# A change to a kernel

A Trainium2 kernel in raw Bass. Each change is traced through the code before it is run; then its result is given, and at the end why.

## The inputs

From the reference program:

~~~python
D_MODEL = 1024
BATCH = 1
SEQ = 256
DEPTH = 2
N_HEADS = 16
QK_NOPE_DIM = 64
QK_ROPE_DIM = 32
QK_DIM = QK_NOPE_DIM + QK_ROPE_DIM
V_HEAD_DIM = 64
Q_LORA_RANK = 384
KV_LORA_RANK = 256
ROPE_THETA = 10000.0
Q_BLOCK = 128
HYENA_WIDTH = 1024
HYENA_ORDER = 2
SHORT_CONV_WIDTH = 3
FILTER_EMB_DIM = 33
FILTER_HIDDEN = 64
DECAY_TARGET = 1e-2
FAST_DECAY_PCT = 0.3
SLOW_DECAY_PCT = 1.5
N_EXPERTS = 16
EC_CAPACITY_FACTOR = 2
EXPERT_FF = 1408
N_BRANCHES = 2
RMS_EPS = 1e-6
COL_Q = 0
COL_KV = COL_Q + Q_LORA_RANK
COL_KROPE = COL_KV + KV_LORA_RANK
COL_HYENA = COL_KROPE + QK_ROPE_DIM
COL_GATE = COL_HYENA + (HYENA_ORDER + 1) * HYENA_WIDTH
IN_COLS = COL_GATE + N_BRANCHES * D_MODEL
kernel_name = "hybrid_mla_hyena_ec_moe_encoder"
~~~

The reference program's inputs, by name, type and shape:

~~~text
x: float32 [1, 256, 1024]
norm1_w: float32 [2, 1024]
w_in: float32 [2, 1024, 5792]
q_a_norm_w: float32 [2, 384]
w_q_b: float32 [2, 384, 1536]
kv_a_norm_w: float32 [2, 256]
w_kv_b: float32 [2, 256, 2048]
q_norm_w: float32 [2, 96]
k_norm_w: float32 [2, 96]
short_conv_w: float32 [2, 3, 3072]
short_conv_b: float32 [2, 3072]
filt_w1: float32 [2, 33, 64]
filt_b1: float32 [2, 64]
filt_freq1: float32 [2, 64]
filt_w2: float32 [2, 64, 64]
filt_b2: float32 [2, 64]
filt_freq2: float32 [2, 64]
filt_w3: float32 [2, 64, 2048]
filt_skip: float32 [2, 2, 1024]
w_attn_branch: float32 [2, 1024, 1024]
w_hyena_branch: float32 [2, 1024, 1024]
w_out: float32 [2, 1024, 1024]
norm2_w: float32 [2, 1024]
router_w: float32 [2, 1024, 16]
expert_w_gate: float32 [2, 16, 1024, 1408]
expert_w_up: float32 [2, 16, 1024, 1408]
expert_w_down: float32 [2, 16, 1408, 1024]
~~~

## The kernel

This version passes the check below. Parts that the changes do not touch are left out, as marked.

~~~python
from contextlib import ExitStack
import concourse.bass as bass
from concourse import mybir
F32 = mybir.dt.float32
ALU = mybir.AluOpType
ACT = mybir.ActivationFunctionType
AX = mybir.AxisListType
ds = bass.ds
P = 128
D, S, DEPTH = 1024, 256, 2
SB, DB = S // P, D // P
NH, NOPE, ROPE, VD = 16, 64, 32, 64
QK = NOPE + ROPE
HALF = ROPE // 2
QR, KVR = 384, 256
LAT = QR + ROPE + KVR
QB, KVB = QR // P, KVR // P
E, FF = 16, 1408
CAP = 2 * S // E
GROUP = P // CAP
NG = E // GROUP
CT = P // CAP
FB = 3
FT = FB * P
NF_TILES = FF // P
TILES = [[FB * j + b for j in range(CT) if FB * j + b < NF_TILES] for b in range(FB)]
QW = [min(FT, FF - FT * j) for j in range(CT)]
# ... lines 28 to 34 stand in the diff
UNIT = DB * 512
NU, RING, RING_UNITS = 17, 5, 14
SLOT_AT = (0, 4096, 9856, 13952, 18176)
SLOT = DB * FF
M1AT = 8192
M2AT = M1AT + DB * LAT
IA = DB + 1
UP_TAIL = 5
A_COLS = IA * FF
GBU = 2 * SLOT - A_COLS
SPARE = 3584
REGION = 12 * 1024 + SPARE + DB * S + 3072
SCR = NF_TILES * D + A_COLS - REGION
# ... lines 48 to 52 left out
C_ID = 0
# ... lines 54 to 57 left out
C_EPS = C_ONES + 1
C_SUM = C_EPS + 1
C_F = C_SUM + E
# ... lines 61 to 63 left out
C_N = C_TRI + P
# ... lines 65 to 71 left out
V_CW = V_KVA + KVB
# ... lines 73 to 76 left out
W_N2, W_RT = 0, DB
EP = 32
W_N = DB + DB * EP
def build(nc, x, vecs, fvecs, qkw_in, consts_in, decay_in, w_lat, w_q_b, units_in,
          filt12, filt3, w_ga, w_gbu, w_down, w_down_last, out):
    with ExitStack() as ctx:
# ... lines 83 to 92 left out
        xnT_t = sb("xnT", DB * S)
        uT_t = region[:, REGION:REGION + 24 * S]
        late = sb("late", FT + 80)
        cst = sb("consts", C_N)
        vec = sb("vec", V_N)
        fvec = sb("fvec", W_N)
        qkw = sb("qkw", 2 * QK)
        small = sb("small", 344)
        ps_t = ctx.enter_context(nc.psum_tensor("ps", [P, 8, 512], F32))
        def bank(b, n=512, off=0, rows=P, row0=0):
            return ps_t[row0:row0 + rows, b, off:off + n]
        ident = cst[:, C_ID:C_ID + P]
        x3 = xt[:, :].rearrange("p (b d) -> p b d", b=SB)
        xnT = xnT_t[:, :].rearrange("p (i s) -> p i s", i=DB)
        xn2 = xnT_t[:, :].rearrange("p (b d) -> p b d", b=SB)
        uT = uT_t[:, :].rearrange("p (c s) -> p c s", s=S)
        aT = aT_t[:, :].rearrange("p (i s) -> p i s", s=S)
# ... lines 110 to 112 left out
        k0 = SB * NH * QK
        k4 = R[:, k0:2 * k0].rearrange("p (b h c) -> p b h c", b=SB, h=NH)
        v_t = R[:, 2 * k0:2 * k0 + SB * D].rearrange("p (b c) -> p b c", b=SB)
# ... lines 116 to 138 left out
        mT = uT_t[:, 2048:4096].rearrange("p (i s) -> p i s", s=S)
        xs = uT_t[:, SCR:SCR + 1024].rearrange("p (i c) -> p i c", i=DB)
        o_sb = uT_t[:, SCR + 1024:SCR + 2048]
        gsel = uT_t[:, SCR + 2048:SCR + 2304].rearrange("p (b c) -> p b c", b=SB)
        gselT = uT_t[:, SCR + 2304:SCR + 2560]
        sil = uT_t[:, SCR + 2560:SCR + 2560 + FT]
        hid_e = sil
        pick = uT_t[:, SCR + 2560 + FT:SCR + 2816 + FT].rearrange("p (b c) -> p b c", b=SB)
        hT = late[:, 0:FT]
        lgT = o_sb[:, 0:S]
        work = o_sb[0:E, S:2 * S]
        picked = o_sb[:, 2 * S:2 * S + SB * E]
        top8 = late[0:E, FT:FT + 8]
        aff = late[:, FT + 16:FT + 16 + SB * E].rearrange("p (b e) -> p b e", b=SB)
        pos = late[:, FT + 48:FT + 48 + SB * E].rearrange("p (b e) -> p b e", b=SB)
        ones = cst[:, C_ONES:C_ONES + 1]
        n1 = small[:, 0:4]
# ... lines 156 to 164 left out
        n2 = small[:, 278:282]
        lmax = small[:, 282:286]
        kt = small[:, 286:288]
        n2b = small[:, 336:338]
# ... lines 169 to 183 left out
        def unit8(n):
            return unit(n).rearrange("p (i c) -> p i c", i=DB)
        wkv = unit(0).rearrange("p (i c) -> p i c", i=KVB)
        wg_a = (ring[:, GBU:2 * SLOT], region[:, NF_TILES * D:NF_TILES * D + A_COLS])
        wg = [[a[:, i * FF:(i + 1) * FF] for i in range(DB)] for a in wg_a]
        wgbu = ring[:, 0:GBU]
        wu = [[a[:, DB * FF:A_COLS]] + [ring[:, i * FF:(i + 1) * FF] for i in range(DB - 1)] for a in wg_a]
        wd = R[:, 0:NF_TILES * D].rearrange("p (r d) -> p r d", r=NF_TILES)
        wd_last = R[:, 0:NF_TILES * D].rearrange("p (c r d) -> p c r d", c=2, r=NF_TILES)
        names = """one_dve consts_in dft_in vec_in fvec_in qkw_in filt_in decay_in wqb_in wgbu_in wga_third_in wu_tail_in out_done
        norm1_rms r_dve r2_dve xT_psum xw_dve xw_act r_psum xnT_dve lat_psum lat_rms lat_ready latT_psum latT_dve latT_act
        filt_psum arg_dve sin_act q_psum q_act kv_psum kv_dve ksq_act qkss_dve qkrms_act qw_pool kw_pool rqk_dve qkr_pool qkw_scaled qk_ready
        proj_psum conv_act conv_dve
        qkT_psum qkT_act score_psum max_dve exp_act p_dve pT_psum pT_dve pv_psum oT_act
# ... lines 198 to 204 stand in the diff
        s = {n: sem(n) for n in names}
        x_in = [sem(f"x_in{t}") for t in range(SB)]
        wlat_in = [sem(f"wlat_in{k}") for k in range(2)]
        wd_in = [sem(f"wd_in{b}") for b in range(3)]
        wga_in = [sem(f"wga_in{i}") for i in range(2)]
# ... lines 210 to 213 left out
        def _(sp):
            for L in range(DEPTH):
                def unit_is_used(n):
                    if n == 0:
                        sp.wait_ge(s["kv_psum"], (L + 1) * 8)
                    elif n < 7:
                        sp.wait_ge(s["proj_psum"], L * 24 + 4 * n)
                    elif n < 11:
                        sp.wait_ge(s["gate_psum"], L * 8 + (4 if n < 9 else 8))
# ... lines 223 to 229 stand in the diff
                else:
                    sp.wait_ge(s["post_dve"], L * 4 + FREE)
                    sp.dma_start(vec[:, :], vecs[L]).then_inc(s["vec_in"], 16)
                sp.wait_ge(s["up_done"], L * E + FREE)
                for k in range(2):
                    cols = slice(DB * LAT // 2 * k, DB * LAT // 2 * (k + 1))
                    sp.dma_start(ring[:, M1AT + cols.start:M1AT + cols.stop], w_lat[L, :, cols]).then_inc(wlat_in[k], 16)
                sp.dma_start(unit(1), units_in[L, 1]).then_inc(unit_in[unit_slot(1)], 16)
                sp.dma_start(m2, w_q_b[L].rearrange("(i p) c -> p i c", p=P)).then_inc(s["wqb_in"], 16)
                sp.dma_start(unit(0), units_in[L, 0]).then_inc(unit_in[unit_slot(0)], 16)
                sp.dma_start(qkw[:, :], qkw_in[ds(L, 1), :].to_broadcast([P, 2 * QK])).then_inc(s["qkw_in"], 16)
                if L == 0:
                    sp.dma_start(cst[:, C_F:C_N], consts_in[:, C_F:C_N]).then_inc(s["dft_in"], 16)
                sp.wait_ge(s["xs_dve"], L * NG * 2 + FREE)
                sp.dma_start(fvec[:, :], fvecs[L]).then_inc(s["fvec_in"], 16)
                def load_gate_a(e):
                    sp.dma_start(wg_a[e % 2], w_ga[L * E + e]).then_inc(wga_in[e % 2], 16)
                def load_gate_b_up(e):
                    sp.dma_start(wgbu, w_gbu[L * E + e]).then_inc(s["wgbu_in"], 16)
                def load_gate_a_first(cols):
                    sp.dma_start(wg_a[0][:, cols], w_ga[L * E, :, cols]).then_inc(wga_in[0], 16)
                def load_gate_a_second(c0, c1):
                    cols = slice(c0 - NF_TILES * D, c1 - NF_TILES * D)
                    sp.dma_start(region[:, c0:c1], w_ga[L * E + 1, :, cols]).then_inc(wga_in[1], 16)
                def load_gate_a_third(cols, arrived):
                    sp.dma_start(wg_a[0][:, cols], w_ga[L * E + 2, :, cols]).then_inc(arrived, 16)
                def load_gate_b_up_last(e):
                    for cols, arrived in ((slice(0, (UP_TAIL - 1) * FF), "wgbu_in"), (slice((UP_TAIL - 1) * FF, GBU), "wu_tail_in")):
                        sp.dma_start(wgbu[:, cols], w_gbu[L * E + e, :, cols]).then_inc(s[arrived], 16)
                def load_down(e):
                    sp.dma_start(R[:, 0:NF_TILES * D], w_down[L * E + e]).then_inc(wd_in[0], 16)
                def load_down_block(e, b, arrived):
                    cols = slice(CT * D * b, CT * D * b + len(TILES[b]) * D)
                    sp.dma_start(R[:, cols], w_down[L * E + e, :, cols]).then_inc(arrived, 16)
# ... lines 264 to 269 left out
                for k, (reader, count) in enumerate((("prod_dve", 2), ("prod_dve", 4), ("prod_dve", 4))):
                    sp.wait_ge(s[reader], L * 4 + count)
# ... lines 272 to 274 left out
                load_gate_a_first(slice(UNIT, A_COLS))
                unit_is_used(11)
                unit_is_used(12)
                sp.wait_ge(s["merged_dve"], L * 8 + 3)
                load_gate_b_up(0)
                sp.wait_ge(s["merged_dve"], L * 8 + 6)
                load_gate_a_second(12 * 1024, 12 * 1024 + SPARE)
                unit_is_used(13)
                load_gate_a_first(slice(0, UNIT))
                for b in range(FB):
                    unit_is_used(RING_UNITS + b)
                    load_down_block(0, b, wd_in[0])
                    if b == 0:
                        sp.wait_ge(s["merged_dve"], (L + 1) * 8)
# ... lines 289 to 295 stand in the diff
                        sp.wait_ge(s["gate_h"], L * E + 1)
                        load_gate_a_third(slice(0, 4 * FF), s["wga_third_in"])
                        sp.wait_ge(s["gate_a"], L * E + 1)
                        load_gate_a_third(slice(4 * FF, A_COLS), wga_in[0])
# ... lines 300 to 310 stand in the diff
                    else:
                        for b, (c0, c1) in enumerate(((0, NF_TILES), (NF_TILES, 2 * NF_TILES - 3), (2 * NF_TILES - 3, 2 * NF_TILES))):
                            cols = slice(c0 * HW, c1 * HW)
                            sp.dma_start(R[:, cols], w_down_last[L, :, cols]).then_inc(wd_in[b], 16)
            for k, (rows, cols) in enumerate(((slice(0, S), slice(0, HW)), (slice(0, P), slice(HW, D)), (slice(P, S), slice(HW, D)))):
                sp.wait_ge(s["x_dve"], DEPTH * E * 4 + X_FREE - 2 + k)
                sp.dma_start(out[0, rows, cols].rearrange("(b p) d -> p b d", p=P),
                             x3[:, rows.start // P:rows.stop // P, cols]).then_inc(s["out_done"], 16)
            sp.wait_ge(s["out_done"], 48)
        @block.gpsimd
        def _(pool):
            for L in range(DEPTH):
# ... lines 323 to 334 left out
                pool.drain()
# ... lines 336 to 343 left out
                for it in range(4):
                    pool.wait_ge(s["habs_act"], L * 4 + it + 1)
                    nc.gpsimd.tensor_tensor(habs[:, 0:HW], habs[:, 0:HW], habs[:, HW:2 * HW],
                                            ALU.add).then_inc(s["habs_pool"], 1)
        @block.tensor
        def _(pe):
            mm = nc.tensor.matmul
            tp = nc.tensor.transpose
            def unit_arrived(L, n):
                if n >= RING_UNITS:
                    pe.wait_ge(late_in[n - RING_UNITS], 16 * (L + 1))
                else:
                    pe.wait_ge(unit_in[unit_slot(n)], 16 * (L * UNITS_IN_SLOT[unit_slot(n)] + n // RING + 1))
            for n in ("gate_done", "up_done", "o_psum"):
                pe.sem_inc(s[n], FREE)
            for L in range(DEPTH):
                pe.wait_ge(s["consts_in"], 16)
# ... lines 361 to 420 left out
                pe.wait_ge(s["dft_in"], 16)
                pe.wait_ge(s["filt_in"], 48 * (L + 1))
                mm(bank(7, S), w12[0:33, 0:P], cst[0:33, C_FEAT:C_FEAT + S],
                   start=True, stop=True).then_inc(s["filt_psum"], 1)
                pe.wait_ge(s["wqb_in"], 16 * (L + 1))
                pe.wait_ge(s["latT_dve"], 2 * (L + 1))
                pe.wait_ge(s["latT_act"], L + 1)
                for g in range(6):
# ... lines 429 to 435 left out
                    if g == 1:
                        pe.wait_ge(s["consts_in"], 16)
                        pe.wait_ge(s["sin_act"], 2 * L + 1)
                        mm(bank(7, S), w12[:, 64:64 + P], h1T, start=True, stop=True).then_inc(s["filt_psum"], 1)
# ... lines 440 to 578 left out
                def branch(i, g):
# ... lines 580 to 587 left out
                    elif g == 0:
                        pe.wait_ge(s["merged_dve"], L * 8 + i - 1)
# ... lines 590 to 632 left out
                from_spectrum(3)
                branch(1, 0)
                branch(0, 1)
                branch(1, 1)
# ... lines 637 to 685 stand in the diff
                m.then_inc(s["leftT_psum"], 1)
                pe.wait_ge(s["dft_in"], 16)
                pe.wait_ge(s["picked_dve"], L + 1)
                tri = cst[:, C_TRI:C_TRI + P]
                mm(bank(6, SB * E, S), tri, picked, start=True, stop=False)
                mm(bank(6, E, S + E), ones.to_broadcast([P, P]), picked[:, 0:E], start=False,
# ... lines 692 to 698 stand in the diff
                        for t in range(SB):
                            m = mm(bank(i // 4, P, (i % 4) * P), xn2[:, t, i * P:(i + 1) * P], pick[:, t],
                                   start=t == 0, stop=t == SB - 1)
                        if i % 4 == 3:
                            m.then_inc(s["xs_psum"], 1)
                    for q in range(GROUP):
                        e = g * GROUP + q
                        n = L * E + e
                        def product(b, w, i):
                            for j in range(CT):
                                m = mm(bank(b, QW[j], rows=CAP, row0=CAP * j), xs[:, i, q * CAP:(q + 1) * CAP],
                                       w[i][:, j * FT:j * FT + QW[j]], start=i == 0, stop=i == DB - 1)
                            return m
                        if q % 2 == 0:
                            pe.wait_ge(wga_in[0], L * (8 * E + 16) + 32 * g + 16 * (q // 2) + 32)
                        else:
                            pe.wait_ge(wga_in[1], L * (8 * E + 64) + 32 * g + 16 * (q // 2) + 80)
                        if q == 2:
                            pe.wait_ge(s["wga_third_in"], 16 * (L + 1))
                        pe.wait_ge(s["sil_act"], n + FREE)
                        for i in range(DB):
                            if q == 0 and i % 4 == 0:
                                pe.wait_ge(s["xs_dve"], 2 * (L * NG + g) + i // 4 + 1 + FREE)
                            m = product(2, wg[q % 2], i)
                            if i == 3:
                                m.then_inc(s["gate_h"], 1)
                        m.then_inc(s["gate_done"], 1)
                        pe.wait_ge(s["hid_dve"], n + FREE)
                        product(3, wu[q % 2], 0).then_inc(s["gate_a"], 1)
                        pe.wait_ge(s["wgbu_in"], 16 * (L * E + 1 + e))
                        for i in range(1, DB):
                            if last and q == GROUP - 1 and i == UP_TAIL:
                                pe.wait_ge(s["wu_tail_in"], 16 * (L + 1))
# ... lines 732 to 734 left out
                        for t in range(SB):
                            m = tp(bank(4, P, t * P), gsel[:, t], ident)
                        m.then_inc(s["gselT_psum"], 1)
                        pe.wait_ge(s["hid_dve"], n + 1 + FREE)
                        for b in range(FB):
                            r = CAP * len(TILES[b])
                            m = tp(bank(5, r, b * P), hid_e[0:r, b * P:(b + 1) * P], ident[0:r, 0:r])
# ... lines 742 to 746 left out
                        if last and q == GROUP - 1:
                            last_output(n)
                            return
                        for b in range(FB):
                            for c in range(2):
                                for j in range(len(TILES[b])):
                                    m = mm(bank(c, rows=CAP, row0=CAP * j),
# ... lines 754 to 765 left out
                def to_tokens(n, k, t, c):
                    pe.wait_ge(s["x_dve"], n * 4 + max(k - 1, 0) + X_FREE)
                    mm(bank(6 + k % 2), gselT[:, t * P:(t + 1) * P], o_sb[:, c * 512:(c + 1) * 512],
                       start=True, stop=True).then_inc(s["y2_psum"], 1)
                def last_output(n):
                    def tiles(c, r0, r1):
                        for r in range(r0, r1):
                            b, j = r // CT, r % CT
                            m = mm(bank(c, rows=CAP, row0=CAP * j), hT[:, b * P + CAP * j:b * P + CAP * (j + 1)],
# ... lines 775 to 782 left out
                    for t in range(SB):
                        to_tokens(n, t, t, 0)
                    pe.wait_ge(wd_in[2], 16 * (L + 1))
                    tiles(1, NF_TILES - 3, NF_TILES).then_inc(s["o_psum"], 1)
# ... lines 787 to 795 stand in the diff
            def conv(L, b):
                ch = uT_block(b)
                act.wait_ge(s["proj_psum"], L * 24 + b + 1)
                af(uT[:, ch], bank(b % 2, S), ACT.Identity, bias=vec[:, V_CB + ch:V_CB + ch + 1],
                   scale=vec[:, V_CW + 24 + ch:V_CW + 25 + ch]).then_inc(s["conv_act"], 1)
            def load_sqrt_table():
                af(small[:, 339:340], small[:, 338:339], ACT.Sqrt)
            eps = cst[:, C_EPS:C_EPS + 1]
            act.dma_start(cst[:, 0:C_F], consts_in[:, 0:C_F]).then_inc(s["consts_in"], 16)
            act.dma_start(vec[:, :], vecs[0]).then_inc(s["vec_in"], 16)
            act.wait_ge(s["one_dve"], 1)
            for n in ("sil_act", "o_act"):
                act.sem_inc(s[n], FREE)
            for L in range(DEPTH):
                load_sqrt_table()
                def squares_of_x(t):
# ... lines 812 to 815 left out
                    af(W[:, t * D:(t + 1) * D], x3[:, t], ACT.Square, accum_out=n1[:, t:t + 1])
                squares_of_x(0)
                act.wait_ge(s["vec_in"], 16 * (L + 1))
                for b in (0, 1, 3):
                    act.wait_ge(s["xT_psum"], L * 2 + 1 + b // 2)
                    for i in (2 * b, 2 * b + 1):
                        m = af(xw[:, i], bank(b, S, (i % 2) * S), ACT.Copy, scale=vec[:, V_N1 + i:V_N1 + i + 1])
                    m.then_inc(s["xw_act"], 1)
                squares_of_x(1)
                act.wait_ge(s["consts_in"], 16)
                act.drain()
                af(n1[:, 2:4], n1[:, 0:2], ACT.Sqrt, bias=eps, scale=1.0 / D).then_inc(s["norm1_rms"], 1)
                act.dma_start(w12, filt12[L]).then_inc(s["filt_in"], 16)
                for t in range(SB):
                    act.dma_start(w3[64 * t:64 * (t + 1)], filt3[L]).then_inc(s["filt_in"], 16)
                act.wait_ge(s["lat_psum"], L + 1)
                for t in range(SB):
                    af(uT_t[:, t * KSC:t * KSC + QR], bank(4 + 2 * t, QR), ACT.Square, accum_out=lr[:, t:t + 1])
                    af(uT_t[:, t * KSC + QR:t * KSC + QR + KVR], bank(5 + 2 * t, KVR), ACT.Square,
                       accum_out=lr[:, 2 + t:3 + t])
                act.wait_ge(s["r2_dve"], L + 1)
                act.drain()
# ... lines 838 to 843 left out
                af(latT[:, 3], bank(3, S, S), ACT.Copy, scale=vec[:, V_KVA:V_KVA + 1]).then_inc(s["latT_act"], 1)
                conv(L, 1)
                act.wait_ge(s["arg_dve"], 2 * L + 1)
                af(h1T, rr[:, 2 * S:3 * S], ACT.Sin).then_inc(s["sin_act"], 1)
                qsq_flat = uT_t[:, 3072:6144]
                for g in range(6):
# ... lines 850 to 852 left out
                    af(q_t[:, t, c * 512:(c + 1) * 512], bank((3 + g) % 7), ACT.Copy).then_inc(s["q_act"], 1)
# ... lines 854 to 858 left out
                for t in range(SB):
                    act.wait_ge(s["kv_dve"], L * 8 + 4 * t + 2)
                    af(ksq[:, t], k4[:, t, :, 0:NOPE], ACT.Square).then_inc(s["ksq_act"], 1)
                act.dma_start(decay, decay_in).then_inc(s["decay_in"], 16)
                act.wait_ge(s["qkss_dve"], L + 1)
                af(rqk[:, :], ssqk[:, :], ACT.Sqrt, bias=eps, scale=1.0 / QK).then_inc(s["qkrms_act"], 1)
# ... lines 865 to 867 left out
                for h in range(NH + 1):
                    if h < NH:
                        act.wait_ge(s["qkT_psum"], L * NH + h + 1)
                        af(qkT[0:QK, h % 2], bank(2, rows=QK), ACT.Copy).then_inc(s["qkT_act"], 1)
                        act.wait_ge(s["max_dve"], L * NH + h + 1)
                        for t in range(SB):
                            c = 2 * (h % 2) + t
                            m = af(p_t[:, h % 2, t], bank(3 + h % 2, S, t * S), ACT.Exp, bias=nmax[:, c:c + 1],
                                   accum_out=rsum[:, c:c + 1])
                        m.then_inc(s["exp_act"], 1)
                        conv(L, next(blocks))
                    if h >= 1 and h % 2 == 0:
                        g = h - 1
                        act.wait_ge(s["pv_psum"], L * (NH // 2) + g // 2 + 1)
                        af(aT[:, g // 2], bank(7, S), ACT.Copy).then_inc(s["oT_act"], 1)
                def sigmoids(i, dst, b):
                    act.wait_ge(s["gate_psum"], L * 8 + i + 1)
                    af(dst, bank(b), ACT.Sigmoid).then_inc(s["sig_act"], 1)
                sigmoids(0, sg[0], 2)
                def abs_h(it):
# ... lines 888 to 890 left out
                    af(habs, W[:, 1024 * (it % 2):1024 * (it % 2 + 1)], ACT.Abs).then_inc(s["habs_act"], 1)
                def z_out(it):
                    act.wait_ge(s["zT_psum"], L * 4 + it + 1)
                    for par in range(2):
                        m = af(z_t[:, it % 2, par], bank(par), ACT.Copy)
                    m.then_inc(s["z_act"], 1)
                def odd_filter(it):
                    n, c = it // 2, it % 2
                    for f in range(2):
                        act.wait_ge(s["dft_psum"], L * 8 + 2 * it + f + 1)
                        af(spec[0:NK, n, 2 + f, c * HW:(c + 1) * HW], bank(4 + 2 * f, rows=NK),
                           ACT.Copy).then_inc(s["hodd_act"], 1)
                def odd_z(it):
                    if it >= 1:
                        act.wait_ge(s["prod_dve"], L * 4 + it)
                    for f in range(2):
                        act.wait_ge(s["zf_psum"], L * 8 + 2 * it + f + 1)
                        af(ab[:, 2 + f], bank(2 * f + 1, rows=NK), ACT.Copy).then_inc(s["odd_act"], 1)
# ... lines 909 to 925 left out
                sigmoids(4, sg[4], 7)
                z_out(3)
                sigmoids(5, sg[5], 7)
# ... lines 929 to 963 stand in the diff
                    act.wait_ge(s["hid_dve"], n + FREE)
                    af(sil[:, 0:2 * P], bank(2, 2 * P), ACT.Silu)
                    af(sil[0:ROWS_LAST, 2 * P:FT], bank(2, P, 2 * P, rows=ROWS_LAST),
                       ACT.Silu).then_inc(s["sil_act"], 1)
                    act.wait_ge(s["gselT_psum"], n + 1)
                    af(gselT, bank(4, S), ACT.Copy).then_inc(s["gselT_act"], 1)
                    if last:
# ... lines 971 to 973 left out
                    af(o_sb[:, 0:512], bank(0), ACT.Copy).then_inc(s["o_act"], 1)
                with act.Fori(0, E - 1) as e:
# ... lines 976 to 978 left out
        def _(dve):
            tt, ts, stt = nc.vector.tensor_tensor, nc.vector.tensor_scalar, nc.vector.scalar_tensor_tensor
            recip, copy, reduce = nc.vector.reciprocal, nc.vector.tensor_copy, nc.vector.tensor_reduce
            def conv(L, b):
# ... lines 983 to 987 left out
                dve.drain()
                stt(uT[:, ch, 0:S - 1], bank(pb, S - 1, 1), vec[:, V_CW + 48 + ch:V_CW + 49 + ch],
                    uT[:, ch, 0:S - 1], ALU.mult, ALU.add).then_inc(s["conv_dve"], 1)
            def sine_argument(L, k):
# ... lines 992 to 994 left out
                ts(a, bank(7, S, rows=64), vec[0:64, c:c + 1], vec[0:64, c + 1:c + 2], ALU.add, ALU.mult)
                dve.drain()
                ts(turns, a, 1.0 / TWO_PI, ROUND, ALU.mult, ALU.add)
                dve.drain()
                ts(turns, turns, ROUND, None, ALU.subtract)
                dve.drain()
                src = a
                for part in TWO_PI_PARTS:
                    stt(rest, turns, -part, src, ALU.mult, ALU.add)
                    dve.drain()
                    src = rest
                ts(rest, rest, PI_BELOW, -PI_BELOW, ALU.min, ALU.max).then_inc(s["arg_dve"], 1)
            def rope(T, A, B, cos, sin, swap=None):
# ... lines 1008 to 1010 left out
                dve.drain()
                tt(T[:, :, 0], A[:, :, 0], B[:, :, 0], ALU.subtract)
                tt(T[:, :, 1], A[:, :, 1], B[:, :, 1], ALU.add)
            nc.vector.memset(small[:, 338:339], 1.0).then_inc(s["one_dve"], 1)
# ... lines 1015 to 1017 left out
            for L in range(DEPTH):
                dve.wait_ge(s["vec_in"], 16 * (L + 1))
# ... lines 1020 to 1024 left out
                recip(n1[:, 0:2], n1[:, 2:4]).then_inc(s["r_dve"], 1)
                dve.drain()
# ... lines 1027 to 1035 left out
                dve.drain()
                lr_kt = lr[:, 0:4].rearrange("p (k t) -> p k t", t=SB)
                tt(lr_kt, lr_kt, n1[:, 0:2].unsqueeze(1).to_broadcast([P, 2, SB]), ALU.mult)
                dve.drain()
# ... lines 1040 to 1049 left out
                ts(latT[:, 4], bank(4, S), vec[:, V_KVA + 1:V_KVA + 2], None, ALU.mult).then_inc(s["latT_dve"], 1)
# ... lines 1051 to 1053 left out
                dve.wait_ge(s["qkw_in"], 16 * (L + 1))
                ts(qkw[:, 0:QK], qkw[:, 0:QK], QK ** -0.5, None, ALU.mult).then_inc(s["qkw_scaled"], 1)
                dve.wait_ge(s["consts_in"], 16)
# ... lines 1057 to 1061 left out
                dve.drain()
                reduce(kss, krA2, AX.X, ALU.add)
                dve.drain()
# ... lines 1065 to 1085 left out
                dve.drain()
# ... lines 1087 to 1091 left out
                recip(rqk[:, :], rqk[:, :]).then_inc(s["rqk_dve"], 1)
                dve.drain()
                for t in range(SB):
# ... lines 1095 to 1110 left out
                    dve.drain()
# ... lines 1112 to 1115 left out
                for h in range(NH + 1):
                    g = h - 1
                    if h >= 1:
# ... lines 1119 to 1121 left out
                        dve.drain()
# ... lines 1123 to 1127 left out
                    if h < NH:
                        dve.wait_ge(s["score_psum"], L * NH + h + 1)
                        reduce(nmax[:, 2 * (h % 2):2 * (h % 2) + 2],
                               bank(3 + h % 2).rearrange("p (t k) -> p t k", t=SB), AX.X, ALU.max,
                               negate=True).then_inc(s["max_dve"], 1)
                    if h >= 1:
                        dve.wait_ge(s["pT_psum"], L * NH + g + 1)
                        copy(W[:, 1024 + 512 * (g % 2):1536 + 512 * (g % 2)], bank(5 + g % 2)).then_inc(s["pT_dve"], 1)
                    if h < NH - 1:
                        conv(L, next(blocks))
                def decayed(it):
                    if it == 0:
                        dve.wait_ge(s["decay_in"], 16 * (L + 1))
# ... lines 1141 to 1149 left out
                for it in range(4):
# ... lines 1151 to 1154 left out
                    for f in range(2):
# ... lines 1156 to 1158 left out
                        tt(odd, even, odd, ALU.subtract).then_inc(s["spec_dve"], 1)
                    dve.wait_ge(s["hsum_psum"], L * 4 + it + 1)
                    k = n * DB + 4 * c
                    copy(hsum[:, k:k + 4], bank(2, 4)).then_inc(s["spec_dve"], 1)
                    dve.drain()
                    recip(hinv[:, k:k + 4], hsum[:, k:k + 4])
                    tt(hskip[:, k:k + 4], hsum[:, k:k + 4], vec[:, V_SKIP + k:V_SKIP + k + 4], ALU.mult)
                    dve.drain()
                def sums(it):
                    dve.drain()
                    for f in range(2):
# ... lines 1170 to 1172 left out
                        tt(odd, even, odd, ALU.subtract).then_inc(s["b_dve"], 1)
                def products(it):
# ... lines 1175 to 1178 left out
                    dve.drain()
                    tt(terms[:, :], ab[:, :], filt, ALU.mult)
                    dve.drain()
                    for f in range(2):
                        tt(ab_f[f], ab_f[f], filt_f[1 - f], ALU.mult)
                    dve.drain()
                    tt(terms_f[0], terms_f[0], terms_f[1], ALU.subtract)
                    dve.drain()
                    tt(terms_f[1], ab_f[0], ab_f[1], ALU.add).then_inc(s["prod_dve"], 1)
                def spectrum(it):
                    dve.drain()
                    if it >= 1:
                        dve.wait_ge(s["y_psum"], L * 8 + 2 * it)
                    for par, op in enumerate((ALU.add, ALU.subtract)):
                        m = tt(yf[:, 2 * par:2 * par + 2], terms[:, 0:2], terms[:, 2:4], op)
                    m.then_inc(s["yf_dve"], 1)
                def gate_z(it):
                    n, c = it // 2, it % 2
                    for jj in range(2):
# ... lines 1198 to 1204 left out
                        dve.drain()
# ... lines 1206 to 1226 left out
                for i in range(DB):
                    dve.wait_ge(s["sig_act"], L * 8 + i + 1)
                    dve.wait_ge(s["branch_psum"], L * 8 + i + 1)
                    gm = gm_t[:, i % 2]
# ... lines 1231 to 1262 stand in the diff
                    nc.vector.max(top8, left)
                    dve.drain()
                    m = nc.vector.match_replace(work, top8, left, -1.0)
                    dve.drain()
# ... lines 1267 to 1269 left out
                ts(picked, bank(7, SB * E), 0.0, None, ALU.is_lt).then_inc(s["picked_dve"], 1)
                dve.wait_ge(s["rank_psum"], L + 1)
                dve.drain()
                tt(pos_flat, picked, bank(6, SB * E, S), ALU.mult)
                dve.drain()
                def group(g, last):
                    for t in range(SB):
                        m = tt(pick[:, t].rearrange("p (q c) -> p q c", q=GROUP),
                               cst[:, C_IOTA:C_IOTA + P].rearrange("p (q c) -> p q c", q=GROUP),
                               pos[:, t, ds(g * GROUP, GROUP)].unsqueeze(2).to_broadcast([P, GROUP, CAP]),
                               ALU.is_equal)
                    m.then_inc(s["pick_dve"], 1)
                    for b in range(2):
                        dve.wait_ge(s["xs_psum"], 2 * (L * NG + g) + b + 1)
                        tt(xs[:, 4 * b:4 * b + 4], bank(b).rearrange("p (i c) -> p i c", i=4),
                               fvec[:, W_N2 + 4 * b:W_N2 + 4 * b + 4].unsqueeze(2).to_broadcast([P, 4, P]),
                               ALU.mult).then_inc(s["xs_dve"], 1)
                    for q in range(GROUP):
                        e = g * GROUP + q
                        n = L * E + e
                        for t in range(SB):
                            m = ts(gsel[:, t], cst[:, C_IOTA:C_IOTA + P], pos[:, t, ds(e, 1)],
                                   aff[:, t, ds(e, 1)], ALU.is_equal, ALU.mult)
                        m.then_inc(s["gsel_dve"], 1)
                        dve.wait_ge(s["sil_act"], n + 1 + FREE)
                        dve.wait_ge(s["up_done"], n + 1 + FREE)
                        tt(hid_e[:, 0:2 * P], sil[:, 0:2 * P], bank(3, 2 * P), ALU.mult)
                        tt(hid_e[0:ROWS_LAST, 2 * P:FT], sil[0:ROWS_LAST, 2 * P:FT],
                           bank(3, P, 2 * P, rows=ROWS_LAST), ALU.mult).then_inc(s["hid_dve"], 1)
                        dve.wait_ge(s["hT_psum"], n + 1)
                        copy(hT[:, 0:2 * P + ROWS_LAST], bank(5, 2 * P + ROWS_LAST)).then_inc(s["hT_dve"], 1)
                        for k in range(4):
                            t, c = k // 2, k % 2
                            if last and q == GROUP - 1:
                                t, c = c, t
                            if k == (2 if last and q == GROUP - 1 else 0):
                                dve.wait_ge(s["o_psum"], n + 1 + FREE)
                                copy(o_sb[:, 512:1024], bank(1)).then_inc(s["o_dve"], 1)
                            dve.wait_ge(s["y2_psum"], n * 4 + k + 1)
                            xc = x3[:, t, c * 512:(c + 1) * 512]
                            tt(xc, xc, bank(6 + k % 2), ALU.add).then_inc(s["x_dve"], 1)
# ... lines 1311 to 1350 left out
def kernel(**inputs):
# ... lines 1352 to 1355 left out
    def cols(v):
# ... lines 1357 to 1411 left out
~~~

## The check

Each version is built for the chip and then run in the instruction-level simulator with its race detector on. The run must end, and the outputs must be finite and agree with the reference within bounds. A version can fail by a data race, a semaphore race, a deadlock, NaN or inf, wrong values, a read of memory that it has not written, or a refusal by the build. The simulator fills memory that was never written with NaN and refuses most reads of bytes that still belong to an earlier tile.

## Change 1, to the kernel above

~~~diff
--- before.py
+++ after.py
@@ -28,7 +28,7 @@
 ROWS_LAST = CAP * len(TILES[FB - 1])
 NF = 384
 HW = 512
-WARM = 4
+WARM = 5
 EPS = 1e-6
 FREE = 1
 X_FREE = 3
@@ -198,7 +198,7 @@
         f3_psum h_dve habs_act habs_pool dft_psum hsum_psum hodd_act spec_dve
         zT_psum z_act zf_psum odd_act b_dve prod_dve yf_dve y_psum post_dve
         gate_psum branch_psum sig_act merged_dve
-        wout_psum xmid_dve norm2_rms xn2_act xn2T_psum xn2T_dve xn2T_act lgT_psum lgT_dve lg_psum lmax_dve lexp_act
+        wout_psum xmid_dve n2_dve norm2_rms xn2_act xn2T_psum xn2T_dve xn2T_act lgT_psum lgT_dve lg_psum lmax_dve lexp_act
         aff_dve affT_psum left_dve leftT_psum picked_dve rank_psum
         pick_dve xs_psum xs_dve gsel_dve gselT_psum gselT_act gate_h gate_a gate_done up_done sil_act hid_dve hT_psum hT_dve
         o_half_psum o_psum o_act o_dve y2_psum x_dve""".split()
@@ -223,7 +223,7 @@
                     elif n < 15:
                         sp.wait_ge(s["branch_psum"], L * 8 + (4 if n < 13 else 8))
                     else:
-                        sp.wait_ge(s["wout_psum"], L * 4 + 2 * (n - 14))
+                        sp.wait_ge(s["wout_psum"], L * 4 + (3 if n == 15 else 4))
                 if L == 0:
                     for t in range(SB):
                         sp.dma_start(x3[:, t], x[0, t * P:(t + 1) * P]).then_inc(x_in[t], 16)
@@ -289,7 +289,7 @@
                         load_gate_a_second(REGION - 3072, REGION + 2048)
                 load_gate_a_second(NF_TILES * D, 12 * 1024)
                 load_gate_a_second(REGION + 2048, REGION + SCR)
-                sp.wait_ge(s["lgT_psum"], L + 1)
+                sp.wait_ge(s["lgT_psum"], (L + 1) * SB)
                 load_gate_a_second(12 * 1024 + SPARE, REGION - 3072)
                 for e in range(1, E):
                     if e == 1:
@@ -300,11 +300,11 @@
                     elif e < E - 2:
                         sp.wait_ge(s["gate_a"], L * E + e)
                         load_gate_a(e + 1)
-                    elif e == E - 1:
-                        sp.wait_ge(s["gate_a"], L * E + e - 1)
-                        load_gate_a(e)
                     sp.wait_ge(s["up_done"], L * E + e + FREE)
                     (load_gate_b_up if e < E - 1 else load_gate_b_up_last)(e)
+                    if e == E - 2:
+                        sp.wait_ge(s["gate_a"], L * E + e)
+                        load_gate_a(e + 1)
                     sp.wait_ge(s["o_psum"], L * E + e + FREE)
                     if e < E - 1:
                         load_down(e)
@@ -637,49 +637,62 @@
                 for i in range(2, DB):
                     branch(i, 0)
                     branch(i, 1)
-                def x_transposed(c):
-                    for t in range(SB):
-                        pe.wait_ge(s["xmid_dve"], L * 4 + 2 * c + t + 1)
-                        for b in (2 * c, 2 * c + 1):
-                            for i in (2 * b, 2 * b + 1):
-                                m = tp(bank(b, P, i % 2 * S + t * P), x3[:, t, i * P:(i + 1) * P], ident)
-                            if t == 1:
-                                m.then_inc(s["xn2T_psum"], 1)
+                def w_out(t, c, k0, k1):
+                    if t == 0 and k0 == 0:
+                        unit_arrived(L, 15 + c)
+                    for k in range(k0, k1):
+                        if t == 0 and c == 0 and k == DB - 1:
+                            pe.wait_ge(s["merged_dve"], (L + 1) * 8)
+                        m = mm(bank(4 + 2 * t + c), mT[:, k, t * P:(t + 1) * P], unit8(15 + c)[:, k],
+                               start=k == 0, stop=k == DB - 1)
+                    if k1 == DB:
+                        m.then_inc(s["wout_psum"], 1)
+                def x_transposed(t, c):
+                    pe.wait_ge(s["xmid_dve"], L * 4 + 2 * t + c + 1)
+                    for b in (2 * c, 2 * c + 1):
+                        for i in (2 * b, 2 * b + 1):
+                            m = tp(bank(b, P, i % 2 * S + t * P), x3[:, t, i * P:(i + 1) * P], ident)
+                        m.then_inc(s["xn2T_psum"], 1)
+                def logits_by_k(t):
+                    for i in range(DB):
+                        if i % 4 == 0:
+                            pe.wait_ge(s["xn2T_dve"], 4 * L + 2 * t + 1 + i // 4)
+                            pe.wait_ge(s["xn2T_act"], 4 * L + 2 * t + 1 + i // 4)
+                        m = mm(bank(4, P, t * P, rows=EP, row0=EP * (i % 4)),
+                               fvec[:, W_RT + i * EP:W_RT + (i + 1) * EP], aT[:, i, t * P:(t + 1) * P],
+                               start=i < 4, stop=i >= 4)
+                    m.then_inc(s["lgT_psum"], 1)
+                def logits(t):
+                    pe.wait_ge(s["lgT_dve"], 2 * L + t + 1)
+                    mm(bank(5, E, t * E), lgT[:, t * P:(t + 1) * P], cst[:, C_SUM:C_SUM + E],
+                       start=True, stop=True).then_inc(s["lg_psum"], 1)
                 pe.wait_ge(s["merged_dve"], L * 8 + 7)
-                for c in range(2):
-                    n = 15 + c
-                    unit_arrived(L, n)
-                    for t in range(SB):
-                        if c and t:
-                            x_transposed(0)
-                        for k in range(DB):
-                            if c == 0 and t == 0 and k == DB - 1:
-                                pe.wait_ge(s["merged_dve"], (L + 1) * 8)
-                            m = mm(bank(4 + 2 * c + t), mT[:, k, t * P:(t + 1) * P], unit8(n)[:, k],
-                                   start=k == 0, stop=k == DB - 1)
-                        m.then_inc(s["wout_psum"], 1)
-                x_transposed(1)
+                pe.wait_ge(s["consts_in"], 16)
+                w_out(0, 0, 0, DB)
+                w_out(0, 1, 0, DB)
+                w_out(1, 0, 0, DB)
+                x_transposed(0, 0)
+                x_transposed(0, 1)
+                w_out(1, 1, 0, 3)
                 pe.wait_ge(s["fvec_in"], 16 * (L + 1))
-                for i in range(DB):
-                    if i % 4 == 0:
-                        pe.wait_ge(s["xn2T_dve"], 2 * L + 1 + i // 4)
-                        pe.wait_ge(s["xn2T_act"], 2 * L + 1 + i // 4)
-                    m = mm(bank(4, S, rows=EP, row0=EP * (i % 4)), fvec[:, W_RT + i * EP:W_RT + (i + 1) * EP], aT[:, i],
-                           start=i < 4, stop=i >= 4)
-                m.then_inc(s["lgT_psum"], 1)
-                pe.wait_ge(s["consts_in"], 16)
-                pe.wait_ge(s["lgT_dve"], L + 1)
-                for t in range(SB):
-                    m = mm(bank(5, E, t * E), lgT[:, t * P:(t + 1) * P], cst[:, C_SUM:C_SUM + E], start=True, stop=True)
-                m.then_inc(s["lg_psum"], 1)
-                pe.wait_ge(s["aff_dve"], L + 1)
+                logits_by_k(0)
+                x_transposed(1, 0)
+                w_out(1, 1, 3, 6)
+                logits(0)
+                w_out(1, 1, 6, DB)
+                x_transposed(1, 1)
+                logits_by_k(1)
+                logits(1)
+                def warm(count):
+                    for _ in range(count):
+                        mm(bank(0, S), ident, x3[:, 0, 0:S], start=True, stop=True)
+                warm(2)
+                pe.wait_ge(s["aff_dve"], (L + 1) * SB)
                 for t in range(SB):
                     m = tp(bank(6, P, t * P, rows=E), aff[:, t], ident)
                 m.then_inc(s["affT_psum"], 1)
                 pe.wait_ge(s["consts_in"], 16)
-                pe.wait_ge(s["xn2_act"], L + 1)
-                for _ in range(WARM):
-                    mm(bank(0, S), ident, xn2[:, 0, 0:S], start=True, stop=True)
+                warm(WARM)
                 pe.wait_ge(s["left_dve"], L + 1)
                 for t in range(SB):
                     m = tp(bank(7, E, t * E), work[:, t * P:(t + 1) * P], ident[0:E, 0:E])
@@ -692,7 +705,7 @@
                    stop=True).then_inc(s["rank_psum"], 1)
                 def group(g, last):
                     pe.wait_ge(s["pick_dve"], L * NG + g + 1)
-                    pe.wait_ge(s["xn2_act"], L + 1)
+                    pe.wait_ge(s["xn2_act"], (L + 1) * SB)
                     pe.wait_ge(s["o_act"], L * E + g * GROUP + FREE)
                     pe.wait_ge(s["o_dve"], L * E + g * GROUP + FREE)
                     for i in range(DB):
@@ -787,9 +800,8 @@
                     pe.wait_ge(s["o_dve"], n + 1 + FREE)
                     for t in range(SB):
                         to_tokens(n, SB + t, t, 1)
-                with pe.Fori(0, NG - 1) as g:
-                    group(g, False)
-                group(NG - 1, True)
+                for g in range(NG):
+                    group(g, g == NG - 1)
         @block.scalar
         def _(act):
             af = nc.scalar.activation
@@ -929,35 +941,46 @@
                 odd_z(3)
                 for i in range(6, DB):
                     sigmoids(i, sg[i], 7)
-                def squares(c):
-                    act.wait_ge(s["xmid_dve"], L * 4 + 2 * c + 2)
-                    for t in range(SB):
-                        af(xnT_t[:, t * HW:(t + 1) * HW], x3[:, t, c * HW:(c + 1) * HW], ACT.Square,
-                           accum_out=(n2, n2b)[c][:, t:t + 1])
+                def squares(t, c):
+                    act.wait_ge(s["xmid_dve"], L * 4 + 2 * t + c + 1)
+                    af(xnT_t[:, D + c * HW:D + (c + 1) * HW], x3[:, t, c * HW:(c + 1) * HW], ACT.Square,
+                       accum_out=(n2, n2b)[c][:, t:t + 1])
                     act.drain()
-                def scaled_copies(b):
-                    act.wait_ge(s["xn2T_psum"], L * 4 + b + 1)
+                def mean_of_first(t):
+                    af(n2[:, 2 + t:3 + t], n2[:, t:t + 1], ACT.Identity, bias=eps, scale=1.0 / D)
+                    act.drain()
+                def root(t):
+                    af(n2[:, 2 + t:3 + t], n2b[:, t:t + 1], ACT.Sqrt, bias=n2[:, 2 + t:3 + t],
+                       scale=1.0 / D).then_inc(s["norm2_rms"], 1)
+                def scaled_copies(t, b):
+                    act.wait_ge(s["xn2T_psum"], L * 8 + 4 * t + b + 1)
                     for i in (2 * b, 2 * b + 1):
-                        m = af(aT[:, i], bank(b, S, (i % 2) * S), ACT.Copy, scale=fvec[:, W_N2 + i:W_N2 + i + 1])
+                        m = af(aT[:, i, t * P:(t + 1) * P], bank(b, P, (i % 2) * S + t * P), ACT.Copy,
+                               scale=fvec[:, W_N2 + i:W_N2 + i + 1])
                     m.then_inc(s["xn2T_act"], 1)
+                def normed(t):
+                    act.wait_ge(s["n2_dve"], L * SB + t + 1)
+                    af(xn2[:, t], x3[:, t], ACT.Copy, scale=n2[:, t:t + 1]).then_inc(s["xn2_act"], 1)
                 load_sqrt_table()
-                squares(0)
+                squares(0, 0)
                 act.wait_ge(s["fvec_in"], 16 * (L + 1))
-                af(n2[:, 2:4], n2[:, 0:2], ACT.Identity, bias=eps, scale=1.0 / D)
-                scaled_copies(1)
-                scaled_copies(3)
-                squares(1)
+                mean_of_first(0)
+                squares(0, 1)
+                root(0)
+                scaled_copies(0, 1)
+                scaled_copies(0, 3)
+                normed(0)
+                squares(1, 0)
+                mean_of_first(1)
+                scaled_copies(1, 1)
+                squares(1, 1)
+                root(1)
+                scaled_copies(1, 3)
                 for t in range(SB):
-                    m = af(n2[:, 2 + t:3 + t], n2b[:, t:t + 1], ACT.Sqrt, bias=n2[:, 2 + t:3 + t], scale=1.0 / D)
-                m.then_inc(s["norm2_rms"], 1)
-                act.wait_ge(s["lmax_dve"], L + 1)
-                for t in range(SB):
-                    m = af(aff[:, t], bank(5, E, t * E), ACT.Exp, bias=lmax[:, t:t + 1],
-                           scale=n2[:, t:t + 1], accum_out=lmax[:, 2 + t:3 + t])
-                m.then_inc(s["lexp_act"], 1)
-                for t in range(SB):
-                    m = af(xn2[:, t], x3[:, t], ACT.Copy, scale=n2[:, t:t + 1])
-                m.then_inc(s["xn2_act"], 1)
+                    act.wait_ge(s["lmax_dve"], L * SB + t + 1)
+                    af(aff[:, t], bank(5, E, t * E), ACT.Exp, bias=lmax[:, t:t + 1],
+                       scale=n2[:, t:t + 1], accum_out=lmax[:, 2 + t:3 + t]).then_inc(s["lexp_act"], 1)
+                normed(1)
                 def expert(e, last):
                     n = L * E + e
                     act.wait_ge(s["gate_done"], n + 1 + FREE)
@@ -1231,32 +1254,50 @@
                     tt(gm, sg[i], bank(2 * (i % 2) + 1), ALU.mult)
                     dve.drain()
                     tt(mT[:, i], gm[:, 0:S], gm[:, S:2 * S], ALU.add).then_inc(s["merged_dve"], 1)
-                for k in range(4):
-                    c, t = k // 2, k % 2
+                def x_mid(k):
+                    t, c = k // 2, k % 2
                     dve.wait_ge(s["wout_psum"], L * 4 + k + 1)
                     xc = x3[:, t, c * 512:(c + 1) * 512]
                     tt(xc, xc, bank(4 + k), ALU.add).then_inc(s["xmid_dve"], 1)
+                def scaled_copies(t, b):
+                    dve.wait_ge(s["xn2T_psum"], L * 8 + 4 * t + b + 1)
+                    for i in (2 * b, 2 * b + 1):
+                        m = ts(aT[:, i, t * P:(t + 1) * P], bank(b, P, (i % 2) * S + t * P),
+                               fvec[:, W_N2 + i:W_N2 + i + 1], None, ALU.mult)
+                    m.then_inc(s["xn2T_dve"], 1)
+                def logits_by_k(t):
+                    dve.wait_ge(s["lgT_psum"], L * SB + t + 1)
+                    copy(lgT[:, t * P:(t + 1) * P], bank(4, P, t * P)).then_inc(s["lgT_dve"], 1)
+                def inverse_norm(t):
+                    dve.wait_ge(s["norm2_rms"], L * SB + t + 1)
+                    recip(n2[:, t:t + 1], n2[:, 2 + t:3 + t]).then_inc(s["n2_dve"], 1)
+                def largest(t):
+                    dve.wait_ge(s["lg_psum"], L * SB + t + 1)
+                    reduce(lmax[:, t:t + 1], bank(5, E, t * E), AX.X, ALU.max, negate=True)
+                    dve.drain()
+                    tt(lmax[:, t:t + 1], lmax[:, t:t + 1], n2[:, t:t + 1], ALU.mult).then_inc(s["lmax_dve"], 1)
+                def affinities(t):
+                    dve.wait_ge(s["lexp_act"], L * SB + t + 1)
+                    recip(lmax[:, 2 + t:3 + t], lmax[:, 2 + t:3 + t])
+                    dve.drain()
+                    ts(aff[:, t], aff[:, t], lmax[:, 2 + t:3 + t], None, ALU.mult).then_inc(s["aff_dve"], 1)
                 dve.wait_ge(s["fvec_in"], 16 * (L + 1))
-                for b in (0, 2):
-                    dve.wait_ge(s["xn2T_psum"], L * 4 + b + 1)
-                    for i in (2 * b, 2 * b + 1):
-                        m = ts(aT[:, i], bank(b, S, (i % 2) * S), fvec[:, W_N2 + i:W_N2 + i + 1], None, ALU.mult)
-                    m.then_inc(s["xn2T_dve"], 1)
-                dve.wait_ge(s["lgT_psum"], L + 1)
-                copy(lgT, bank(4, S)).then_inc(s["lgT_dve"], 1)
-                dve.wait_ge(s["norm2_rms"], L + 1)
-                recip(n2[:, 0:2], n2[:, 2:4])
-                dve.wait_ge(s["lg_psum"], L + 1)
-                reduce(lmax[:, 0:2], bank(5, SB * E).rearrange("p (t e) -> p t e", t=SB), AX.X, ALU.max,
-                       negate=True)
-                dve.drain()
-                tt(lmax[:, 0:2], lmax[:, 0:2], n2[:, 0:2], ALU.mult).then_inc(s["lmax_dve"], 1)
-                dve.wait_ge(s["lexp_act"], L + 1)
-                recip(lmax[:, 2:4], lmax[:, 2:4])
-                dve.drain()
-                for t in range(SB):
-                    m = ts(aff[:, t], aff[:, t], lmax[:, 2 + t:3 + t], None, ALU.mult)
-                m.then_inc(s["aff_dve"], 1)
+                x_mid(0)
+                x_mid(1)
+                x_mid(2)
+                scaled_copies(0, 0)
+                scaled_copies(0, 2)
+                inverse_norm(0)
+                logits_by_k(0)
+                scaled_copies(1, 0)
+                largest(0)
+                x_mid(3)
+                scaled_copies(1, 2)
+                inverse_norm(1)
+                logits_by_k(1)
+                largest(1)
+                affinities(0)
+                affinities(1)
                 dve.wait_ge(s["affT_psum"], L + 1)
                 left = bank(6, S, rows=E)
                 for _ in range(CAP // 8):
~~~

### Trace

1. The hunks, in order.
   - `WARM` goes from 4 to 5.
   - Semaphore `n2_dve` is added.
   - SP: the wait for unit 15 on `wout_psum` changes, and the `lgT_psum` wait becomes `(L+1)*SB`. The gate-A load of expert 15 moves into the pass `e == E-2`.
   - PE: output projection, transposes and router logits are split by token block t and interleaved (banks 0-7; mT, x3, aT, lgT). The warm matmuls read x3 into bank 0, `xn2_act` counts SB per layer, and `pe.Fori` becomes a Python loop.
   - ACT: squares, root, copies, normed and Exp run per t (n2, n2b, xnT_t, aT, aff, lmax).
   - DVE: x_mid, copies, lgT, inverse, max and affinities run per t.

2. SP, units. Unit 15 is the c=0 weight. PE finishes (0,0), (0,1), (1,0), (1,1) as counts 1 to 4, so unit 15's last reader is count 3 and unit 16's is count 4. The code has `3 if n == 15 else 4`, which closes this.

3. SP, gate A. At e=14 the wait is `gate_a >= L*E+14`, expert 13's read of `wu[1][0]`, which is the last use of `wg_a[1]`'s buffer. The load is expert 15's into `wg_a[1]`. PE's wait for q=3, g=3, L=0 is 96+16+80 = 192. The increments are 80 from the five pieces of expert 1 plus 7*16 for experts 3 to 15, or 192. Expert 14's own gate A was loaded at e=13, so there is no cycle.

4. Is there a deadlock in the new interleaving (L=0)?
   - DVE x_mid(0..2) need `wout_psum` 1, 2, 3, which PE gives before x_transposed(0,0).
   - `xn2T_psum` counts b0..b3 of t=0 as 1-4 and of t=1 as 5-8. The waits are `8L+4t+b+1`, which match.
   - ACT root(0) needs `xmid_dve` 2. DVE inverse_norm(0) then gives `n2_dve` 1 for normed(0).
   - PE logits_by_k(0) needs dve 2 and act 2, both already issued. `logits(0)` needs `lgT_dve` 1.
   - w_out(1,1,6,8) gives `wout_psum` 4, then x_mid(3), x_transposed(1,1), copies (1,2) and (1,3), root(1), and `lgT_dve` 2.
   
   Every wait has an earlier producer, so no cycle appears.

5. PSUM bytes. w_out writes bank 4+2t+c and x_mid(k) reads bank 4+k with k=2t+c, which agree. Bank 4 is reused by logits_by_k(0) after `xmid_dve` 1, and bank 5 by logits(0) after `xmid_dve` 2. Banks 0-3 are rewritten for t=1 only after xn2T_dve and xn2T_act reach 2. Bank 7 holds the open (1,1) group, and nothing else starts a group there between k=0 and k=7. logits_by_k(1) clears only the has_written bits of bank 4, and the Trainium skill's PSUM page says data stays; t=0 has been copied out by then.

6. Do ACT Exp(0) and PE logits(1) meet in bank 5? Exp(0) reads columns 0-15 after `lmax_dve` 1. logits(1) writes columns 16-31 after `lgT_dve` 2. The latter follows DVE's largest(0), but no printed wait holds PE for Exp(0), and none holds DVE's largest(1) reduce for it either. The bytes are disjoint and the bank and quadrants are the same. The PSUM page says that overlap in time there is a collision, even for two reads. Exp(0) comes behind the last scaled copy on ACT. Nothing printed fixes whether they overlap, so this stays a possible bank conflict.

7. n2 and lmax. `squares` ends in a drain, `mean_of_first` drains before `root` reads its bias, and DVE's recip of n2 is followed by the reduce and a drain before `tt` reads it. Exp reads `n2[:, t]` after `lmax_dve`, which follows recip. normed waits `n2_dve`. These are ordered.

8. xnT_t. Squares write columns 1024-2047 (xn2[:,1]) and normed(0) writes 0-1023. normed(1) comes after all squares and their drains. PE reads of xnT precede w_out in program order. The group waits `(L+1)*SB`, both normed copies. Closed.

9. Warm matmuls write bank 0 columns 0-255. The DVE reads of bank 0 for t=1 were waited for by `xn2T_dve` 3. They read x3[:,0,0:256], final since `xmid_dve` 1; the next DVE write to it waits `y2_psum` from later PE work. Closed.

10. aT. Copies write columns t*P.. only, and PE reads the same t slice. The gate load over the later region waits `lgT_psum` 2. Closed by `(L + 1) * SB`.

11. lgT is now written earlier than before: during w_out(1,1), not after all of w_out. Which bytes are these? `lgT = o_sb[:, 0:S]` and `o_sb = uT_t[:, SCR + 1024:SCR + 2048]`.
    - NF_TILES = 1408//128 = 11 and A_COLS = 9*1408 = 12672.
    - REGION = 12288+3584+2048+3072 = 20992.
    - SCR = 11264+12672-20992 = 2944.
    - So lgT is uT_t[3968:4224], and `lgT[:, 0:P]` is uT_t[3968:4096].

12. mT is `uT_t[:, 2048:4096]` with 256 columns per i. Block 7 is 3840-4095, and its t=1 half, `mT[:, 7, P:2P]`, is 3968-4095. That is exactly the range of lgT's t=0 half.

13. Order of these accesses. PE: w_out(1,1,0,3), logits_by_k(0) (`lgT_psum` 1), x_transposed(1,0), w_out(1,1,3,6), logits(0) with `pe.wait_ge(s["lgT_dve"], 2 * L + t + 1)`, then `w_out(1, 1, 6, DB)`. DVE's `copy(lgT[:, t * P:(t + 1) * P], bank(4, P, t * P)).then_inc(s["lgT_dve"], 1)` is therefore complete before k=6 and k=7 of w_out(1,1). At k=7, `mT[:, k, t * P:(t + 1) * P]` reads partial logits. In the old order the DVE copy waited for an `lgT_psum` issued after all of w_out, so the overlap was harmless.

14. Is this a race? No. w_out(1,0) at k=7 precedes the copy through `lgT_psum`, and w_out(1,1) at k=7 follows it through `lgT_dve`. The read is ordered, initialized and finite; it simply has the wrong contents.

15. Effect: for tokens 128-255 and columns 512-1023, one of eight contraction blocks uses router partial sums in place of merged activations. The error enters x3 through x_mid(3), then norm 2, the logits of t=1, expert choice, and both layers. That is not rounding-size.

16. Other placement. The gate load to uT_t 2048-2943 follows the loop whose b=2 pass waits unit 16 (`wout_psum` 4), so it does not disturb mT. The Python loop on PE gives integers to the same wait expressions; its indices are legal.

17. Ranking. The overwrite of `mT[:, 7, 128:256]` by `lgT[:, 0:128]` happens on every schedule and is forced by `lgT_dve`. The bank 5 meeting of Exp(0) with logits(1) or largest(1) is only possible and depends on timing or on how banks are policed. The forecast is a run that ends with finite but wrong outputs, with a bank conflict as the lesser alternative.

Verdict before the run: it gives wrong values (chance of passing: 4 in 100).

### Result

The version failed with a data race.

~~~text
PsumBankConflict: PSUM bank conflict (core 0): PE WRITE(ps) and the earlier Activation READ(ps) both use PSUM bank 5, partitions 0-31, and nothing orders them: the earlier instruction is Activation instruction #179 and engine PE is only synchronized with Activation instructions through #178.
Prior Instruction I-6966 : ACT Activation wait:S[lmax_dve]>=1 out=[dt.float32@late_set+400:[[464, 128], [1, 16]], dt.float32@small_set+284:[[344, 128], [1, 1]]] in=[dt.float32@ps_set+2560:[[4096, 128], [1, 16]], dt.float32@small_set+282:[[344, 128], [1, 1]], dt.float32@small_set+278:[[344, 128], [1, 1]], 0] func=ActivationFunctionType.Exp  update:S[lexp_act]++1
Current Instruction I-1624 :  PE Matmult wait:S[lgT_dve]>=2 out=[dt.float32@ps_set+2576:[[4096, 128], [1, 16]]] in=[dt.float32@consts_set+322:[[1618, 128], [1, 16]], dt.float32@region_set+25088:[[27136, 128], [1, 128]]] start_tensor_calc=True stop_tensor_calc=True tile_size=(128, 128) tile_position=(0, 0)  update:S[lg_psum]++1
~~~

## Trying a fix

Step 6 holds: ACT #179 is Exp(0) reading bank 5, and PE's logits(1) waits only `lgT_dve` 2. That write needs `lexp_act`, which also orders `largest(1)`. Steps 11-13 name a second fault: `lgT` must leave `mT`, so it takes the free last quarter of `o_sb`.

~~~diff
--- before.py
+++ after.py
@@ -146,5 +146,5 @@
         pick = uT_t[:, SCR + 2560 + FT:SCR + 2816 + FT].rearrange("p (b c) -> p b c", b=SB)
         hT = late[:, 0:FT]
-        lgT = o_sb[:, 0:S]
+        lgT = o_sb[:, 3 * S:4 * S]
         work = o_sb[0:E, S:2 * S]
         picked = o_sb[:, 2 * S:2 * S + SB * E]
@@ -665,4 +665,6 @@
                 def logits(t):
                     pe.wait_ge(s["lgT_dve"], 2 * L + t + 1)
+                    if t > 0:
+                        pe.wait_ge(s["lexp_act"], L * SB + t)
                     mm(bank(5, E, t * E), lgT[:, t * P:(t + 1) * P], cst[:, C_SUM:C_SUM + E],
                        start=True, stop=True).then_inc(s["lg_psum"], 1)
~~~

Exp(0) needs only `largest(0)` and copies whose transposes precede logits(1), so the wait closes no cycle; Exp(1) follows Exp(0), so the count is safe. `lgT` becomes uT_t[4736:4992], clear of `mT`, `work` and `picked`, and later accesses of `o_sb` use it already. The remaining risk is a left-out alias there or another bank meeting in the interleaving; the recounted waits show none. Chance of passing: 85 in 100.

The patched version passed the check.

The run ends without a bank conflict and with outputs in bounds, but not on a chip. It tests the wait and the new `lgT` together, so neither is proven alone. The patch cures the bank meeting and gives up the overlap of Exp(0) with `logits(1)`. "Exp(0) needs only `largest(0)` and copies" is false: on ACT it also stands behind `squares(1, 1)`, which needs `x_mid(3)`; that too precedes `logits(1)`. That the quarter is "free" rests partly on left-out lines.

## Why change 1 failed

The rule comes from the Trainium skill's PSUM page: two engines on one bank and quadrant need an order, even when their columns are disjoint. The old code issued both logits matmuls before one `lg_psum`, so max and Exp began after both writes.

The second fault has its own rule: bytes may be reused for a new value only after the last read of the old one. Before the change `lgT` was written after all of `w_out`, so its overlap with `mT` did no harm.

A chip would be exposed to the first fault too: the PSUM page says an actual overlap raises `PSUM_COLLISION` and mostly gives the reader wrong data. Whether these two overlap in time was not run.

The trace in hindsight. Step 6 found the pair and the missing wait, then closed on "Nothing printed fixes whether they overlap, so this stays a possible bank conflict". It assumed that a conflict needs overlap in time. The check includes a race detector, and for that a missing order is enough; the step had already shown that no wait supplies one. Step 17 therefore ranked a certain report below wrong values, which only the final comparison would show.

Steps 11 to 15 hold. The message's `region_set+25088` equals 20992+3968+128, the t=1 half of `lgT`, which confirms the address arithmetic. The patched version lacks that overlap, since its `lgT` starts at 4736, beyond `mT`'s end at 4096. Wrong values from it were not seen in a run: the detector stopped the first version before the comparison, and the patched version mends both faults.

To carry over. When a PSUM stage is split per block so that one block is still being read while the next is written, check the order of every two engines by bank and quadrant, not by column. A missing order is what the race detector reports, and it does so before any wrong value reaches the final comparison.
